# A change to a kernel

A Trainium2 kernel in raw Bass. Each change is traced through the code before it is run; then its result is given, and at the end why.

## The inputs

From the reference program:

~~~python
D_MODEL = 1024
BATCH = 1
SEQ = 256
DEPTH = 1
CHUNK = 64
N_META = 16
META_PAD = (CHUNK - N_META % CHUNK) % CHUNK
RMS_EPS = 1e-6
GLA_HEADS = 4
GLA_DK = D_MODEL // 8
GLA_DV = D_MODEL // 4
GLA_GATE_RANK = 16
GLA_GATE_NORM = 16.0
GLA_QK = GLA_HEADS * GLA_DK
GLA_VW = GLA_HEADS * GLA_DV
SSD_D_INNER = 2 * D_MODEL
SSD_HEADDIM = 64
SSD_HEADS = SSD_D_INNER // SSD_HEADDIM
SSD_GROUPS = 4
SSD_HPG = SSD_HEADS // SSD_GROUPS
SSD_STATE = 128
SSD_CONV = 4
SSD_BC = SSD_GROUPS * SSD_STATE
SSD_XBC = SSD_D_INNER + 2 * SSD_BC
PEER_HEADS = 8
PEER_N_KEYS = 128
PEER_N_EXPERTS = PEER_N_KEYS * PEER_N_KEYS
PEER_KEY_DIM = 256
PEER_HALF = PEER_KEY_DIM // 2
PEER_TOPK = 16
PEER_BLOCK = 256
IN_SPLITS = (GLA_QK, GLA_QK, GLA_VW, GLA_VW, GLA_GATE_RANK, SSD_D_INNER, SSD_XBC, SSD_HEADS, D_MODEL, D_MODEL)
IN_WIDTH = GLA_QK * 2 + GLA_VW * 2 + GLA_GATE_RANK + SSD_D_INNER + SSD_XBC + SSD_HEADS + 2 * D_MODEL
DEPTH_2 = 2
N_A_LAYERS = DEPTH_2 // 2
RET_HEADS = 4
def setup_inputs(seed=0):
    out = dict(first_inputs(seed))
    for name, value in second_inputs(seed + 1).items():
        if name != "x":
            out[name + "_2"] = value
    return out
def setup_inputs(seed=0):
    import zlib
    import numpy as np
    out = dict(_drawn_inputs(seed))
    spreads = {}
    factors = {'ret_norm_post_2': 3.301, 'kv_norm_2': 4.5, 'sb_norm_pre_2': 4.268, 'sb_norm_post_2': 4.96}
    for name, (base, spread) in spreads.items():
        noise = np.random.default_rng([zlib.crc32(name.encode()), seed]).standard_normal(out[name].shape)
        drawn = base * np.exp(spread * noise) if base else spread * noise
        out[name] = __import__('jax').numpy.asarray(drawn.astype(out[name].dtype))
    for name, factor in factors.items():
        out[name] = (out[name] * factor).astype(out[name].dtype)
    return out
~~~

## The kernel

This version passes the check below. Parts that the changes do not touch are left out, as marked.

~~~python
import math
from contextlib import ExitStack
import numpy as np
import concourse.bass as bass
from concourse import mybir
F32 = mybir.dt.float32
F32R = mybir.dt.float32r
U32 = mybir.dt.uint32
ALU = mybir.AluOpType
ACT = mybir.ActivationFunctionType
AX = mybir.AxisListType
D = 1024
NM = 16
TX = 256
T = NM + TX
NTOP = 16
EPS = 1e-6
CH = 1024
NR = 4
NS = 5
AHEAD = 4
XW = 8 * T + 8 * TX
# ... lines 23 to 27 left out
P_LNMIX, P_BGATE, P_GLAN, P_CONVW, P_CONVB, P_DTB, P_ALOG, P_SSDN = 0, 8, 12, 14, 110, 134, 135, 136
P_RPRE, P_KVN, P_SBN, P_FFN, P_FIN, P_GATE2 = 152, 160, 168, 176, 184, 192
NPAR = P_GATE2 + 512
B_FFN, B_FIN, B_RPOST, B_SPOST, B_D = 0, 1024, 2048, 3072, 4096
C_ID, C_SCAN, C_AHEAD, C_IOTA = 0, 128, 128 + 4 * T, 384 + 4 * T
# ... lines 33 to 39 stand in the diff
    out = []
    for which in GATES_XS:
        out.append(("T", "w_in", at[which], 1, 1024))
        at[which] += 128
    return out
def tile_order():
    return [
        ("T", "small", 0, 1, 1024), ("T", "w_in", 512, 4, 1024), ("T", "w_in", 0, 4, 1024), ("T", "w_in", 1024, 8, 1024),
# ... lines 48 to 82 left out
        self.sem, self.count, self.at = sem, 0, {}
    def up(self, *names):
        self.count += 1
        for name in names:
            self.at[name] = self.count
        return self.sem, 1
    def of(self, *names):
        return self.sem, max(self.at[name] for name in names)
# ... lines 91 to 93 left out
    def of(self, *names):
        return self.sem, max(self.at.get(name, 1) for name in names)
# ... lines 96 to 102 left out
        self.engine, self.seen = engine, {}
    def wait_ge(self, sem, value):
        if self.seen.get(sem.name, 0) < value:
            self.seen[sem.name] = value
            self.engine.wait_ge(sem, value)
PAUSE = ("pause",)
# ... lines 109 to 112 left out
        for step in self.steps:
# ... lines 114 to 117 left out
def order_of_work():
    done = set()
    at = {"split": 0, "next": 0, "limit": PEER_END, "bank": 0, "steps": 1, "banks": (0, 1, 2, 3)}
    sides, mid, late, pending, mixed = [], [], [], [], []
    def say(*step):
        done.add(step)
        return step
# ... lines 125 to 134 left out
    def until(*steps):
        while any(x not in done for x in steps):
            assert sides, steps
            yield from side_step()
# ... lines 139 to 242 left out
    def gla_side():
# ... lines 244 to 252 left out
        for _ in range(4):
            yield PAUSE
        for i in range(2):
            yield say("att", i)
            for _ in range(3):
# ... lines 258 to 260 left out
                yield PAUSE
                yield from rows_turned(0)
# ... lines 263 to 268 stand in the diff
            yield say("att_norm", i)
        for _ in range(5):
            yield PAUSE
# ... lines 272 to 286 stand in the diff
    side(gla_side())
    yield say("d_col")
    def silu():
        while late:
            yield say("silu", late.pop())
    def conv(f, i, b):
        yield say("conv", f, i, b)
# ... lines 294 to 302 stand in the diff
            for half in range(2):
                yield say("abs", g, i, half)
# ... lines 305 to 307 left out
        for i in range(2):
            yield say("decay_cb", g, i)
# ... lines 310 to 315 stand in the diff
        yield from decays(0)
    def ssd_side(g):
        for _ in range(5 if g else 8):
# ... lines 319 to 326 left out
        for _ in range(3):
            yield PAUSE
        yield say("ssd_state", g)
        for _ in range(2):
# ... lines 331 to 333 left out
        for i in range(2):
            yield say("ssd_in", g, i)
            yield from ahead.go()
            yield PAUSE
            yield PAUSE
# ... lines 339 to 344 stand in the diff
            yield from ahead.go()
            if not ahead.over:
# ... lines 347 to 351 left out
    def gate_or_x(c, i, b):
# ... lines 353 to 357 left out
        if f >= 8:
            yield from until(("xs_turn", f // 4 - 2, 1))
# ... lines 360 to 364 left out
    yield from stream_T("gx", [(xs if which else gates).pop(0) for which in GATES_XS], gate_or_x)
    yield from silu()
    yield from until(("oT", 1, 1))
    yield from stream_T("ya", range(8), plain("ya"))
    def y_side(g):
        yield say("y_root", g)
# ... lines 371 to 377 stand in the diff
            if j == 1:
                yield PAUSE
        yield PAUSE
    def z(blk, tt, i, b):
        yield say("z_silu", blk, tt, i, b)
        yield from until(("ssd_y", blk, tt))
# ... lines 384 to 388 left out
    yield from until(("yT", 7))
    last = Strand(y_side(3))
    yield from last.go()
    sides.append(last)
    yield say("h_in")
    def mix_all():
        while mixed:
            yield say("mix", mixed.pop(0))
    def mix_side():
        for f in range(4):
            while ("yb", f) not in done:
# ... lines 400 to 402 left out
    def yb(f, i, b):
        yield say("yb_add", f, i, b)
# ... lines 405 to 411 stand in the diff
    yield from side_all()
# ... lines 413 to 422 left out
    def first_half():
        while ("h", 0, 1) not in done:
# ... lines 425 to 436 left out
        for part in range(5):
# ... lines 438 to 477 left out
        before = holds.get(j)
# ... lines 479 to 481 left out
        for _ in range(2):
# ... lines 483 to 503 left out
        for _ in range(4):
# ... lines 505 to 563 left out
    while not tile.over:
# ... lines 565 to 568 left out
    held = []
    def rope(f, i, b):
# ... lines 571 to 576 stand in the diff
            yield say("rope", held.pop(0))
    yield from stream_T("rope", range(16), rope)
# ... lines 579 to 581 left out
    def make(which, upto, *free):
        while turned[which] < upto:
# ... lines 584 to 586 left out
    def ret_side():
        for h in range(4):
            yield say("ret_scores", h)
# ... lines 590 to 595 stand in the diff
                yield say("ret_rows", h, i)
            yield PAUSE
        yield say("ret_root")
        for h in range(4):
            while ("v", 4 + h) not in done:
# ... lines 601 to 632 left out
    def sb_features():
        for k in (3, 1, 2, 4):
            yield say("sb_feature", k, homes[k])
            yield PAUSE
# ... lines 637 to 642 stand in the diff
    yield from stream_T("key", range(8), key)
    yield from side_all()
    def sb_side():
        def gating():
            for h in range(8):
                while ("v2", 4 + h // 2) not in done or ("sb_out", h) not in done:
# ... lines 649 to 652 left out
        while ("query", 0) not in done:
# ... lines 654 to 660 left out
        for h in range(8):
# ... lines 662 to 664 left out
            while h < 7 and ("query", h + 1) not in done:
# ... lines 666 to 671 left out
            for _ in range(2):
                yield from step()
                yield PAUSE
            yield say("sb_sums", h)
            for _ in range(3):
# ... lines 677 to 682 stand in the diff
                yield from step()
                yield PAUSE
        at["steps"] = 3
        for f in range(12):
            while ("sb_gate", f // 2) not in done:
# ... lines 688 to 692 left out
        while not gate.over:
# ... lines 694 to 718 left out
def build(nc, stream, par, rows, con1, con2, xin, xt, meta, subk, peer_uv, out):
    ctx = ExitStack()
    with ctx:
# ... lines 722 to 732 left out
        XH = in_slab("XH", 2 * NS * CH, XW)
        XL = in_slab("XL", 2 * NS * CH + XW, XW)
        C1 = sb("C1", [128, NC1])
        PAR = sb("PAR", [128, NPAR])
        SM = sb("SM", [128, 512])
        AR = sb("AR", [128, ARENA])
        ARR = nc.alloc_sbuf_tensor_at("ARR", [128, ARENA], F32R, offset=nc.sbuf_base - 4 * ARENA)
        ps = [ctx.enter_context(nc.psum_tensor(f"ps{i}", [128, 512], F32)) for i in range(8)]
# ... lines 741 to 748 left out
        XT = place("xt", 11208, 8 + 8 * T)
        XTK = XT[:, 8:8 + 8 * T].rearrange("p (k t) -> p k t", k=8)
        XH0, XL0 = ARR[:, 17872:17872 + 8 * T], ARR[:, 17872 + 8 * T:17872 + 16 * T]
        RBX = place("rbx", 8480, T)
# ... lines 753 to 756 left out
        ss = SM[:, 0:4]
        kT = place("kT", 0, 4 * T).rearrange("p (h t) -> p h t", h=4)
        qT = place("qT", 1088, 1024).rearrange("p (h t) -> p h t", h=4)
        STK = place("STK", 2112, T)
        STN = place("STN", 2384, 384).rearrange("p (i c) -> p i c", i=3)
        vT = place("vT", 2768, 8 * T).rearrange("p (f t) -> p f t", f=8)
# ... lines 763 to 765 left out
        SMT = place("SMT", 8208, T)
        KD = place("KD", 26040, 4 * T).rearrange("p (h t) -> p h t", h=4)
        dts = place("dts", 9568, 6 * T).rearrange("p (j t) -> p j t", j=6)
        vN = place("vN", 11216, 3072).rearrange("p (i v) -> p i v", i=3)
# ... lines 770 to 802 left out
        S = [place(f"S{i}", 8192 + 2048 * i, 2048).rearrange("p (f k) -> p f k", f=16) for i in range(2)]
# ... lines 804 to 853 left out
        RH, SR = SM[:, 20:22], SM[:, 120:122]
# ... lines 855 to 874 left out
        s_x0, s_x1, s_meta, s_con1, s_par, s_d, s_h = (sem(n) for n in ("x0_loaded", "x1_loaded", "meta_loaded", "con1_loaded", "par_loaded",
# ... lines 876 to 885 left out
        def tensor_program(pe, hi, lo, prod, side, act, dve, pool):
# ... lines 887 to 893 left out
            def bank(b):
                if free.get(b):
                    on.wait_ge(*free[b])
            def features(key, at, stride=TX, xh=XH, xl=XL):
                offset = at if isinstance(at, list) else [at + stride * k for k in range(16)]
                return lambda k, t0, n: (xh[:, offset[k] + t0:offset[k] + t0 + n], xl[:, offset[k] + t0:offset[k] + t0 + n], dve.of((key, k)))
# ... lines 900 to 906 stand in the diff
                      "query": features("xsb", 8 * TX), "v2": features("xkv", 0), "sg": features("xsb", 8 * TX), "y2": from_wide}
            consumer = {}
            def columns_of(what, i):
                n = i - LAST["small"]
                if what == "qkv":
                    return (NM, TX) if 5 <= n < 9 else (0, T)
                if what == "conv":
                    return 0, T
                if what == "gx":
                    return (0, T) if GATES_XS[i - LAST["bc"] - 1] else (NM, TX)
                return 0, TX
            for step, *at in order_of_work():
# ... lines 919 to 929 left out
                elif step == "T":
# ... lines 931 to 934 left out
                    if i == 0:
# ... lines 936 to 940 left out
                        for j in (k - 2,) if k < 7 else (5, 6, 7):
                            if j >= 0:
                                _, low, ready = moving[what](j, t0, n)
# ... lines 944 to 969 left out
                elif step == "N":
                    what, i, b, tt, k, last, ends = at
                    xh, xl, ready = moving[what](k, 128 * tt + (NM if what in ("g", "z") else 0), 128)
                    ws = slice(k % 2 * 512, k % 2 * 512 + 512)
# ... lines 974 to 978 left out
                    if ends:
# ... lines 980 to 986 stand in the diff
                        b = 4 + h
                        bank(b)
                        pe.matmul(ps[b][:, 0:T], PAR[32:48, P_GATE2 + h * 128:P_GATE2 + h * 128 + 128], SMT[32:48, :], start=True,
# ... lines 990 to 1179 left out
                elif step == "gather":
                    m, j, _ = at
# ... lines 1182 to 1200 left out
                elif step == "tile_turn":
                    k, _ = at
# ... lines 1203 to 1322 left out
        def scalar_program(a, hi, lo, prod, side, act, dve, pool):
            on = Passed(a)
            slot_of, fence, exp_and_ln = {}, None, False
            def root(name, ss):
                on.wait_ge(*dve.of(("inverse", name)))
                a.activation(SM[0:ss.shape[0], 464:464 + ss.shape[1]], ss, ACT.Sqrt).then_inc(*act.up(("sqrt", name)))
            for step, *at in order_of_work():
                if step == "begin":
                    on.wait_ge(*dve.of("sm_zero"))
                    a.activation(ss[:, 3:4], ss[:, 3:4], ACT.Sqrt).then_inc(*act.up())
                elif step == "raw_x":
                    k, = at
                    t = slice(k * T, k * T + T)
                    on.wait_ge(s_xt[k // 4], 16)
                    on.wait_ge(s_xt[0], 16)
                    a.activation(XH0[:, t], XTK[:, k, :], ACT.Copy, scale=XT[:, k:k + 1]).then_inc(*act.up(("raw_x", k)))
                elif step == "x_roots":
                    on.wait_ge(s_x0, 16)
                    on.wait_ge(*act.now())
                    a.activation(junk[:, 0, :], HX[:, 0, :], ACT.Square, accum_out=ss[:, 0:1]).then_inc(*act.up())
                    on.wait_ge(s_meta, 16)
                    on.wait_ge(*act.now())
                    a.activation(junk[0:16, 0, :], HX[0:16, 2, :], ACT.Square, accum_out=ss[0:16, 2:3]).then_inc(*act.up("x_squares"))
                    root("x", ss[:, 0:3])
# ... lines 1347 to 1356 stand in the diff
                        on.wait_ge(s_extra[i], 16)
                    else:
# ... lines 1359 to 1364 left out
                    a.activation(whi[i % NS][:, :], src, ACT.Copy).then_inc(*hi.up(i))
                elif step == "fence":
# ... lines 1367 to 1375 stand in the diff
                    a.activation(GE[:, :, :], GE[:, :, :], ACT.Exp, scale=-1.0).then_inc(*act.up())
                    on.wait_ge(*act.now())
                    a.activation(GE[:, :, :], GE[:, :, :], ACT.Ln, bias=1.0).then_inc(*act.up("gate_ln"))
                elif step == "gate_scan":
                    on.wait_ge(*dve.of("gate_scan"))
                    a.activation(GX[:, :, :], GG[:, :, :], ACT.Exp, scale=1.0 / 16).then_inc(*act.up("eG"))
                    a.activation(GE[:, :, :], GG[:, :, :], ACT.Exp, scale=-1.0 / 16).then_inc(*act.up("eGn"))
                elif step == "kd":
                    on.wait_ge(*dve.of("kd_diff"))
                    a.activation(KD[:, :, :], KD[:, :, :], ACT.Exp, scale=1.0 / 16).then_inc(*act.up("kd_exp"))
                elif step == "dt_exp":
                    on.wait_ge(*dve.of("dt_abs"))
                    a.activation(de, de, ACT.Exp, scale=-1.0).then_inc(*act.up("dt_exp"))
                    on.wait_ge(s_par, 32)
                    a.activation(SM[W, 8:9], PAR[W, P_ALOG:P_ALOG + 1], ACT.Exp).then_inc(*act.up("a_exp"))
# ... lines 1391 to 1394 left out
                elif step == "g":
                    blk, tt, i, b = at
                    on.wait_ge(*prod.of((i, tt)))
                    a.activation(SG[:, tt, blk * 512:blk * 512 + 512], ps[b][:, :], ACT.Silu, scale=ss[:, tt:tt + 1]).then_inc(*act.up(("g", blk, tt)))
                elif step == "nat":
                    i, = at
# ... lines 1401 to 1407 stand in the diff
                    i, hp = at
                    if i == 2:
                        on.wait_ge(*side.of(("gla_state", i, hp)))
                        a.copy(SGLA[:, 2 * hp:2 * hp + 2, :], ps[7][:, :].rearrange("p (h v) -> p h v", h=2)).then_inc(*act.up(("gla_state", i, hp)))
                elif step == "att":
                    i, = at
                    full = ps[4][:, :].rearrange("p (h t) -> p h t", h=4)
                    on.wait_ge(*side.of(("att", i)))
                    on.wait_ge(*dve.of("att_zero"))
                    a.copy(attS[TOP, i, :, :], full[TOP, :, :]).then_inc(*act.up())
                    a.copy(attS[LOW, i, :, 64:128], full[LOW, :, 64:128]).then_inc(*act.up(("att", i)))
                elif step == "att_squares":
                    i, = at
                    on.wait_ge(*side.of(("att_out", i)))
                    if i:
                        on.wait_ge(*side.of(("oT", 0, 1)))
# ... lines 1424 to 1431 left out
                elif step == "oT":
                    i, g = at
                    on.wait_ge(*side.of(("oT", i, g)))
                    a.activation(XH[:, 8 * T:].rearrange("p (j g t) -> p j g t", g=2, t=TX)[:, :, g, 128 * i:128 * i + 128],
                                 ps[4 + 3 * g][:, :].rearrange("p (j t) -> p j t", j=4), ACT.Copy,
                                 scale=par_(P_GLAN + g)).then_inc(*act.up(("oT", i, g)))
# ... lines 1438 to 1514 left out
                elif step == "h_turn":
# ... lines 1516 to 1518 left out
                    a.activation(XH[:, TX * k:TX * k + TX], ps[k % 4 + 4 * (1 - k // 4)][:, 0:TX], ACT.Copy,
                                 scale=par_(P_FFN + k)).then_inc(*act.up(("h_turn", k)))
# ... lines 1521 to 1541 left out
                elif step == "top":
                    n, part = at
# ... lines 1544 to 1560 left out
                elif step == "tile_turn":
# ... lines 1562 to 1564 left out
                    a.activation(XH[:, TX * k:TX * k + TX], ps[4 + k if k < 4 else k - 4][:, 0:TX], ACT.Copy,
                                 scale=SM[:, 32 + k:33 + k]).then_inc(*act.up(("tile_turn", k)))
# ... lines 1567 to 1587 left out
                elif step == "vg":
# ... lines 1589 to 1591 left out
                    if blk < 4:
                        a.activation(VN[:, tt, 512 * blk:512 * blk + 512], ps[b][:, :], ACT.Copy,
                                     scale=SR[:, tt:tt + 1]).then_inc(*act.up(("vg", blk, tt)))
                    else:
                        a.activation(SGR[:, tt, 512 * (blk - 4):512 * (blk - 4) + 512], ps[b][:, :], ACT.Silu,
                                     scale=SR[:, tt:tt + 1]).then_inc(*act.up(("vg", blk, tt)))
# ... lines 1598 to 1612 left out
                elif step in ("ret_x", "sb_x"):
                    f = at[0]
                    h, _, c = wide_home(step[:-2], f)
# ... lines 1616 to 1639 left out
                elif step == "sb_feature":
                    k, b = at
                    on.wait_ge(*dve.of(("xkv", k)))
                    a.activation(XH[:, 8 * TX + TX * k:8 * TX + TX * k + TX], ps[b][:, 0:256], ACT.Copy,
                                 scale=par_(P_SBN + k)).then_inc(*act.up(("xsb", k)))
# ... lines 1645 to 1688 left out
                elif step == "sb_out":
                    h, = at
                    on.wait_ge(*side.of(("sb_out", h)))
                    a.copy(ON[:, :, 256 * h:256 * h + 256], ps[4 + 2 * (h % 2)][:, :].rearrange("p (i c) -> p i c", i=2)).then_inc(
                        *act.up(("sb_out", h)))
                elif step == "sb_post":
                    root("sb_y", SM[:, 24:26])
# ... lines 1696 to 1706 stand in the diff
                v.tensor_tensor(sq, y, y, ALU.mult).then_inc(*dve.up())
                on.wait_ge(*dve.now())
                v.tensor_tensor(sq, sq, w, ALU.mult).then_inc(*dve.up())
                on.wait_ge(*dve.now())
                v.tensor_scalar(sq, sq, -0.5, 1.5, ALU.mult, ALU.add).then_inc(*dve.up())
                on.wait_ge(*dve.now())
                v.tensor_tensor(sq, sq, y, ALU.mult).then_inc(*dve.up(("root", name)))
            def diagonals(name, dst, scale):
                on.wait_ge(*dve.now())
                v.tensor_scalar(dst[:, 0, :], ident, scale[:, 0:1], None, ALU.mult).then_inc(*dve.up())
                v.tensor_scalar(dst[:, 1, :], ident, scale[:, 1:2], None, ALU.mult).then_inc(*dve.up(name))
# ... lines 1718 to 1746 left out
            for step, *at in order_of_work():
# ... lines 1748 to 1750 left out
                elif step == "raw_x":
                    k, = at
                    t = slice(k * T, k * T + T)
                    on.wait_ge(*act.of(("raw_x", k)))
                    v.scalar_tensor_tensor(XL0[:, t], XTK[:, k, :], XT[:, k:k + 1], XH0[:, t].bitcast(F32), ALU.mult,
                                           ALU.subtract).then_inc(*dve.up(("raw_x", k)))
                elif step == "x_roots":
                    on.wait_ge(s_x1, 16)
                    on.wait_ge(*dve.of("sm_zero"))
                    v.tensor_tensor_reduce(junk[:, 1, :], HX[:, 1, :], HX[:, 1, :], 1.0, 0.0, ALU.mult, ALU.add, ss[:, 1:2]).then_inc(*dve.up())
                    on.wait_ge(*act.of("x_squares"))
                    root("x", ss[:, 0:3], D)
                    on.wait_ge(*dve.now())
                    on.wait_ge(s_con1, 16)
# ... lines 1765 to 1791 stand in the diff
                    on.wait_ge(*hi.of(i))
                    v.tensor_tensor(wlo[i % NS][:, :], src, whi[i % NS][:, :].bitcast(F32), ALU.subtract).then_inc(*lo.up(i))
                elif step == "gate_sums":
                    on.wait_ge(s_par, 32)
# ... lines 1796 to 1798 left out
                elif step == "gate_soft":
# ... lines 1800 to 1802 left out
                    v.scalar_tensor_tensor(GX[:, :, :], GX[:, :, :], 0.0, GE[:, :, :], ALU.min, ALU.subtract).then_inc(*dve.up())
# ... lines 1804 to 1807 left out
                elif step == "kd_diff":
                    on.wait_ge(*dve.now())
                    v.tensor_tensor(KD[:, :, 0:16], GG[:, :, 15:16].broadcast_to([128, 4, 16]), GG[:, :, 0:16], ALU.subtract).then_inc(*dve.up())
                    for h in range(4):
                        gx = GG[:, h, 16:T].rearrange("p (c t) -> p c t", c=4)
                        v.tensor_tensor(KD[:, h, 16:T].rearrange("p (c t) -> p c t", c=4), gx[:, :, 63:64].broadcast_to([128, 4, 64]), gx,
                                        ALU.subtract).then_inc(*dve.up("kd_diff"))
# ... lines 1815 to 1864 left out
                elif step == "to_end":
                    on.wait_ge(*dve.now())
                    v.tensor_tensor(de[:, 0:16], STK[W, 15:16].broadcast_to([32, 16]), STK[W, 0:16], ALU.subtract).then_inc(*dve.up())
                    ax = STK[W, 16:T].rearrange("p (i t) -> p i t", i=2)
                    v.tensor_tensor(de[:, 16:T].rearrange("p (i t) -> p i t", i=2), ax[:, :, 127:128].broadcast_to([32, 2, 128]), ax,
                                    ALU.subtract).then_inc(*dve.up("to_end"))
# ... lines 1871 to 1874 left out
                elif step == "decay_row":
                    v.tensor_scalar(SM[W, 32:64], C1[W, C_ID:C_ID + 32], dq[:, 143:144], None, ALU.mult).then_inc(*dve.up())
# ... lines 1877 to 1883 left out
                    v.tensor_tensor(SM[:, 324:356], STN[:, 2, 96:128], STN[:, 2, 32:64], ALU.mult).then_inc(*dve.up("first_end"))
# ... lines 1885 to 1891 stand in the diff
                        on.wait_ge(*side.of(("gla_state", i, hp)))
                        on.wait_ge(*act.of(("gla_state", 2, 1)))
                        for h in (2 * hp, 2 * hp + 1):
                            v.scalar_tensor_tensor(SGLA[:, h, :], SGLA[:, h, :], SM[:, 320 + h:321 + h],
# ... lines 1896 to 1903 stand in the diff
                elif step == "kEn":
                    on.wait_ge(*act.of("eGn"))
                    v.tensor_tensor(kEn[:, :, :], kT[:, :, X], GE[:, :, X], ALU.mult).then_inc(*dve.up())
                elif step == "qEn":
                    v.tensor_tensor(qEn[:, :, :], qT[:, :, :], GE[:, :, X], ALU.mult).then_inc(*dve.up())
                elif step == "kE":
                    v.tensor_tensor(kE[:, :, :], kT[:, :, X], GX[:, :, X], ALU.mult).then_inc(*dve.up("kE"))
# ... lines 1911 to 1916 left out
                elif step == "att":
                    i, = at
                    part = ps[7][:, 0:256].rearrange("p (h t) -> p h t", h=4)
                    mask = C1[:, C_AHEAD:C_AHEAD + 256].bitcast(U32).rearrange("p (h t) -> p h t", h=4)
                    on.wait_ge(*act.of(("att", i)))
                    v.copy_predicated(attS[TOP, i, :, 0:64], mask[TOP, :, :], part[TOP, :, :]).then_inc(*dve.up())
                    v.copy_predicated(attS[LOW, i, :, 64:128], mask[LOW, :, :], part[LOW, :, :]).then_inc(*dve.up(("att", i)))
# ... lines 1924 to 1930 stand in the diff
                        c = slice(h * 256, h * 256 + 256)
                        v.scalar_tensor_tensor(oN[:, c], ps[5 + h // 2][:, (h % 2) * 256:(h % 2) * 256 + 256], SM[:, 16 + h:17 + h],
                                               SG[:, i, c], ALU.mult, ALU.mult).then_inc(*dve.up(("att_norm", i)))
                elif step == "oT":
                    i, g = at
                    place_of = lambda ap: ap[:, 8 * T:].rearrange("p (j g t) -> p j g t", g=2, t=TX)[:, :, g, 128 * i:128 * i + 128]
                    on.wait_ge(*act.of(("oT", i, g)))
                    v.scalar_tensor_tensor(place_of(XL), ps[4 + 3 * g][:, :].rearrange("p (j t) -> p j t", j=4), par_(P_GLAN + g),
                                           place_of(XH).bitcast(F32), ALU.mult, ALU.subtract).then_inc(
                                               *dve.up(("oT", i, g), *[("o_x", k) for k in range(8)]))
# ... lines 1941 to 2049 left out
                elif step == "top":
                    n, part = at
# ... lines 2052 to 2091 left out
                elif step == "gather":
                    m, j, _ = at
# ... lines 2094 to 2122 left out
                elif step == "tile_turn":
                    k, _ = at
                    t = slice(TX * k, TX * k + TX)
                    on.wait_ge(*act.of(("tile_turn", k)))
                    v.scalar_tensor_tensor(XL[:, t], ps[4 + k if k < 4 else k - 4][:, 0:TX], SM[:, 32 + k:33 + k], XH[:, t].bitcast(F32),
                                           ALU.mult, ALU.subtract).then_inc(*dve.up(("tile_turn", k)))
# ... lines 2129 to 2134 left out
                elif step == "mid_roots":
# ... lines 2136 to 2141 left out
                    v.tensor_scalar(w1, SM[:, 16:18], 1.0 / D, EPS, ALU.mult, ALU.add).then_inc(*dve.up())
# ... lines 2143 to 2146 left out
                    on.wait_ge(*dve.now())
                    v.tensor_scalar(w2, rr, 1.0 / D, EPS, ALU.mult, ALU.add).then_inc(*dve.up())
# ... lines 2149 to 2158 stand in the diff
                        c = slice(256 * j, 256 * j + 256)
                        v.tensor_tensor(CS[:, c], CS[:, c], ps[6][:, 0:256], ALU.mult).then_inc(*dve.up("tables"))
                elif step == "rope":
# ... lines 2162 to 2171 left out
                    v.tensor_tensor(y1, y1, t1, ALU.subtract).then_inc(*dve.up())
# ... lines 2173 to 2224 left out
                elif step == "y_home":
# ... lines 2226 to 2228 left out
                    v.scalar_tensor_tensor(XL[:, t], ps[b][:, 0:256], par_(P_KVN + k), XH[:, t].bitcast(F32), ALU.mult, ALU.subtract).then_inc(
                        *dve.up(("xkv", k)))
                elif step == "sb_feature":
                    k, b = at
                    t = slice(8 * TX + TX * k, 8 * TX + TX * k + TX)
                    on.wait_ge(*act.of(("xsb", k)))
                    v.scalar_tensor_tensor(XL[:, t], ps[b][:, 0:256], par_(P_SBN + k), XH[:, t].bitcast(F32), ALU.mult, ALU.subtract).then_inc(
                        *dve.up(("xsb", k)))
                elif step == "ret_post":
                    on.wait_ge(*side.of("h_home"))
                    for half in range(2):
                        for i in range(2):
                            c = slice(512 * half, 512 * half + 512)
                            v.scalar_tensor_tensor(H[:, i, c], YR[:, i, c], SM[:, 24 + i:25 + i], H[:, i, c], ALU.mult, ALU.add).then_inc(
                                *dve.up(("ret_post", half, i)))
# ... lines 2244 to 2254 stand in the diff
                    f, i, b = at
                    on.wait_ge(*prod.of((i, 1)))
                    on.wait_ge(*dve.of("spread_roots"))
                    v.scalar_tensor_tensor(QS[:, f, :], ps[b][:, 0:TX], 128.0 ** -0.5, RB, ALU.mult, ALU.mult).then_inc(*dve.up(("query", f)))
                elif step == "two_keys":
# ... lines 2260 to 2262 left out
                    on.wait_ge(*dve.of("spread_roots"))
# ... lines 2264 to 2324 left out
        def sync_program(sp, hi, lo, prod, side, act, dve, pool):
            on = Passed(sp)
            held = None
            def load(n):
                if n < len(IN_RING):
# ... lines 2330 to 2333 left out
                    sp.dma_start(raw[n % NR][:, :], stream[IN_RING[n]]).then_inc(s_raw[n % NR], 16)
            uses = {}
            for step, *at in order_of_work():
                if step == "begin":
                    half = 8 + 4 * T
                    load(0)
                    sp.dma_start(XT[:, 0:half], xt[:, 0:half]).then_inc(s_xt[0], 16)
                    sp.dma_start(XT[:, half:8 + 8 * T], xt[:, half:8 + 8 * T]).then_inc(s_xt[1], 16)
                    load(1)
                    sp.dma_start(HX[:, 0, :], x_tiles[:, 0, :]).then_inc(s_x0, 16)
                    load(2)
                    sp.dma_start(HX[:, 1, :], x_tiles[:, 1, :]).then_inc(s_x1, 16)
# ... lines 2346 to 2357 stand in the diff
                    sp.dma_start(extra[i], stream[i]).then_inc(s_extra[i], 16)
                elif step == "decay":
                    on.wait_ge(*dve.of("stack"))
                    sp.dma_start(scr.rearrange("i r t -> r i t"), STK[W, 16:T].rearrange("p (i t) -> p i t", i=2)).then_inc(s_scr, 16)
                elif step == "d_col":
                    on.wait_ge(*dve.of("sm_zero"))
                    sp.dma_start(SM[:, 480:512], rows[0:1, B_D:B_D + 32].broadcast_to([128, 32])).then_inc(s_d, 16)
# ... lines 2365 to 2371 stand in the diff
                        src = scr[i, 8 * g:8 * g + 8, :].rearrange("r t -> (r t)").unsqueeze(0).broadcast_to([128, 1024])
                        sp.dma_start(M[:, g % 2, i, :, :].rearrange("p r t -> p (r t)"), src).then_inc(s_bc[g % 2], 16)
                elif step == "h_in":
                    on.wait_ge(*side.of(("xs_turn", 3, 1)))
                    sp.dma_start(H[:, :, :], x_tiles).then_inc(s_h, 16)
                elif step == "gain_in":
                    on.wait_ge(*dve.of(("yb", 7)))
                    sp.dma_start(GW, rows[0:1, B_FFN:B_FFN + 1024].broadcast_to([128, 1024])).then_inc(s_rows, 16)
                    on.wait_ge(*dve.of(("mix", 7)))
                    sp.dma_start(SUBK, subk).then_inc(s_subk, 16)
                elif step == "gather":
                    m, j, _ = at
# ... lines 2384 to 2388 left out
                elif step == "tables_in":
                    on.wait_ge(*side.of(("scores", 15)))
                    sp.dma_start(CS, con2[:, E_COS:E_COS + 512]).then_inc(s_cs, 16)
                    on.wait_ge(*dve.of(("picks", 15)))
                    sp.dma_start(gfin, rows[0:1, B_FIN:B_FIN + 1024].broadcast_to([128, 1024])).then_inc(s_rows, 16)
# ... lines 2394 to 2425 left out
def lay_stream(inp):
# ... lines 2427 to 2430 left out
    small = np.zeros((1024, 128), np.float32)
# ... lines 2432 to 2488 left out
        at = E_RET + 384 * h
# ... lines 2490 to 2523 left out
~~~

## The check

Each version is built for the chip and then run in the instruction-level simulator with its race detector on. The run must end, and the outputs must be finite and agree with the reference within bounds. A version can fail by a data race, a semaphore race, a deadlock, NaN or inf, wrong values, a read of memory that it has not written, or a refusal by the build. The simulator fills memory that was never written with NaN and refuses most reads of bytes that still belong to an earlier tile.

## Change 1, to the kernel above

~~~diff
--- before.py
+++ after.py
@@ -33,7 +33,7 @@
 NC1 = C_IOTA + 16
 E_COS, E_SIN, E_RET, E_NTRI, E_NONE, E_STRICT, E_LIM = 0, 256, 512, 2048, 2176, 2304, 2432
 NC2 = 2560
-RESCALED_AT = {"k2": (0,), "k3": (1,), "q0": (2, 3), "q1": (4,), "q2": (5,), "q3": (6,), "v0": (7,)}
+RESCALED_FROM = 3
 GATES_XS = [0] * 6 + [1, 0] * 10 + [1] * 6
 def gates_and_xs():
     at = [8240, 5136]
@@ -263,6 +263,8 @@
             yield say("att_out", i)
             if i == 0:
                 yield from state_update(0)
+            else:
+                yield say("load_bc", 0)
             yield PAUSE
             yield say("att_squares", i)
             yield PAUSE
@@ -272,15 +274,18 @@
         yield from rows_turned(1)
     unscaled = []
     def qkv(c, i, b):
-        unscaled.append((c, i, b))
+        if c == "small":
+            unscaled.append((c, i, b))
+        else:
+            yield say("qkv", c, i, b)
         if c == "k1":
             yield say("spread_x")
-        if c not in ("small", "k0"):
-            while unscaled:
-                yield say("qkv", *unscaled.pop(0))
-        for k in RESCALED_AT.get(c, ()):
-            yield say("rescaled_x", k)
-        if c == "q1":
+            yield say("qkv", *unscaled.pop())
+        n = i - RESCALED_FROM
+        for k, part in ((n - 2, "low_x"), (n - 1, "high_x"), (n, "scaled_x")):
+            if 0 <= k < 8:
+                yield say(part, k)
+        if c == "k3":
             side(gates_side())
     yield from stream_T("qkv", ["small"] + [f"k{h}" for h in range(4)] + [f"q{h}" for h in range(4)] + [f"v{f}" for f in range(8)], qkv)
     yield from stream_N("g", 2, 8, plain("g"))
@@ -294,9 +299,6 @@
         yield from silu()
         late.append(f)
     def decays(g):
-        yield say("load_bc", g)
-        yield PAUSE
-        yield PAUSE
         yield say("cb", g)
         yield PAUSE
         for i in range(2):
@@ -310,6 +312,7 @@
             yield PAUSE
     def first_side():
         yield say("cbm_zero")
+        yield say("load_bc", 1)
         for i in (2, 0, 1):
             yield say("bn", i)
             yield PAUSE
@@ -339,6 +342,8 @@
             yield from ahead.go()
             yield PAUSE
             yield say("ssd_y", g, i)
+            if i and g < 2:
+                yield say("load_bc", g + 2)
             yield from ahead.go()
             yield PAUSE
         while not ahead.over:
@@ -371,7 +376,7 @@
         yield PAUSE
         while g > 1 and "z" not in done:
             yield PAUSE
-        for _ in range(3):
+        for _ in range(5 if g == 1 else 3):
             yield PAUSE
         for j in range(4):
             yield say("yT", 4 * g + j)
@@ -405,7 +410,7 @@
         done.add(("yb", f))
         mixed.append(f)
     def y_ready(f):
-        yield from until(("yT", f))
+        yield from until(("yT", f if f < 8 else min(15, f + 4)))
     side(mix_side())
     at["steps"] = 2
     yield from stream_T("yb", range(8), yb, kt=16, ready=y_ready)
@@ -571,6 +576,8 @@
         yield say("rx", f, i, b)
         if f % 2:
             held.append(f)
+        if f == 1:
+            yield say("table_diagonals")
         if f == 3:
             yield say("tables")
         while f >= 3 and held:
@@ -590,6 +597,7 @@
             yield PAUSE
             while ("v", h) not in done:
                 yield PAUSE
+            yield PAUSE
             yield say("ret_out", h)
             for i in range(2):
                 yield PAUSE
@@ -637,6 +645,8 @@
             yield PAUSE
     def key(f, i, b):
         yield say("key", f, i, b)
+        if f == 6:
+            yield say("root_diagonals")
         if f == 7:
             yield say("spread_roots")
     side(sb_features())
@@ -677,6 +687,8 @@
                 yield from step()
                 yield PAUSE
             while ("v2", h // 2) not in done:
+                yield PAUSE
+            if h == 0:
                 yield PAUSE
             yield say("sb_out", h)
             for _ in range(2):
@@ -900,7 +912,7 @@
             def from_wide(k, t0, n):
                 xh, xl, c = wide_home("sb", k)
                 return xh[:, c + t0:c + t0 + n], xl[:, c + t0:c + t0 + n], dve.of(("sb_x", k))
-            x, raw_x = features("rescaled_x", 0, T), features("raw_x", 0, T, XH0, XL0)
+            x, raw_x = features("low_x", 0, T), features("raw_x", 0, T, XH0, XL0)
             moving = {"qkv": raw_x, "g": raw_x, "conv": x, "gx": x, "z": x, "ya": features("o_x", 8 * T), "yb": features("yT", y_at),
                       "out": features("mix", 0, TX, MXH, MXL), "pq": features("h_turn", 0), "rope": features("tile_turn", 0),
                       "vg": features("tile_turn", 0), "y1": features("ret_x", ret_at), "key": features("xkv", 0),
@@ -980,7 +992,7 @@
                         m.then_inc(*prod.up((i, tt)))
                 elif step == "qkv":
                     c, i, b = at
-                    free[b] = act.of(c) if c[0] == "v" else dve.of(c)
+                    free[b] = dve.of(c) if c == "small" else act.of(c)
                 elif step == "gate_sums":
                     on.wait_ge(*dve.of("small"))
                     for h in range(4):
@@ -1347,10 +1359,10 @@
                 elif step == "spread_x":
                     on.wait_ge(*side.of("spread_x"))
                     a.copy(RBX, ps[4][:, 0:T]).then_inc(*act.up("spread_x"))
-                elif step == "rescaled_x":
+                elif step == "high_x":
                     k, = at
                     on.wait_ge(*dve.of(("scaled_x", k)))
-                    a.activation(XH[:, k * T:k * T + T], XTK[:, k, :], ACT.Copy, scale=XT[:, k:k + 1]).then_inc(*act.up(("rescaled_x", k)))
+                    a.activation(XH[:, k * T:k * T + T], XTK[:, k, :], ACT.Copy, scale=XT[:, k:k + 1]).then_inc(*act.up(("high_x", k)))
                 elif step == "split":
                     i, = at
                     if i in extra:
@@ -1367,9 +1379,13 @@
                     fence = side.of(("sum", at[0]))
                 elif step == "qkv":
                     c, i, b = at
-                    if c[0] == "v":
+                    if c != "small":
+                        n = int(c[1:])
                         on.wait_ge(*prod.of((i, 1)))
-                        a.copy(vT[:, int(c[1:]), :], ps[b][:, 0:T]).then_inc(*act.up(c))
+                        if c[0] == "q":
+                            a.mul(qT[:, n, :], ps[b][:, 0:TX], 128.0 ** -0.5).then_inc(*act.up(c))
+                        else:
+                            a.copy((kT if c[0] == "k" else vT)[:, n, :], ps[b][:, 0:T]).then_inc(*act.up(c))
                 elif step == "gate_soft":
                     a.preload_act_table_set(EXP_AND_LN)
                     on.wait_ge(*dve.of("gate_abs"))
@@ -1401,7 +1417,8 @@
                     for g in (0, 2) if i != 1 else (0,):
                         on.wait_ge(*side.of(("nat", i, g)))
                         if g == 0:
-                            a.activation(vN[:, i, 0:512], ps[4][:, :], ACT.Copy, scale=ss[:, i:i + 1]).then_inc(*act.up(("nat", i, 0)))
+                            on.wait_ge(*dve.of("x_scales"))
+                            a.activation(vN[:, i, 0:512], ps[4][:, :], ACT.Copy, scale=SM[:, 404 + i:405 + i]).then_inc(*act.up(("nat", i, 0)))
                         else:
                             a.copy(kdN[:, i // 2, :], ps[6][:, :]).then_inc(*act.up(("nat", i, 2)))
                 elif step == "gla_state":
@@ -1696,11 +1713,11 @@
         def vector_program(v, hi, lo, prod, side, act, dve, pool):
             on = Passed(v)
             slot_of, landed, uses = {}, {}, {}
-            def root(name, sq, n):
+            def root(name, sq, n, eps=EPS):
                 w, y = SM[0:sq.shape[0], 440:440 + sq.shape[1]], SM[0:sq.shape[0], 464:464 + sq.shape[1]]
                 if n:
                     on.wait_ge(*dve.now())
-                    v.tensor_scalar(w, sq, 1.0 / n, EPS, ALU.mult, ALU.add).then_inc(*dve.up())
+                    v.tensor_scalar(w, sq, 1.0 / n, eps, ALU.mult, ALU.add).then_inc(*dve.up())
                 on.wait_ge(*dve.now())
                 v.reciprocal(sq, w).then_inc(*dve.up(("inverse", name)))
                 on.wait_ge(*act.of(("sqrt", name)))
@@ -1765,27 +1782,25 @@
                     v.tensor_scalar(RD[0:16, 0:16], C1[0:16, C_ID:C_ID + 16], ss[0:16, 2:3], None, ALU.mult).then_inc(*dve.up())
                     for i in range(2):
                         v.tensor_scalar(RD[:, 16 + 128 * i:144 + 128 * i], ident, ss[:, i:i + 1], None, ALU.mult).then_inc(*dve.up("x_diagonals"))
+                    v.tensor_tensor(SM[:, 404:407], ss[:, 0:3], ss[:, 0:3], ALU.mult).then_inc(*dve.up("x_scales"))
+                    v.tensor_scalar(SM[:, 400:402], SM[:, 440:442], EPS, None, ALU.mult).then_inc(*dve.up("x_eps"))
                 elif step == "qkv":
                     c, i, b = at
-                    n = int(c[1:]) if c != "small" else 0
-                    if c[0] != "v":
+                    if c == "small":
                         on.wait_ge(*prod.of((i, 1)))
                         on.wait_ge(*act.of("spread_x"))
-                        if c == "small":
-                            v.tensor_tensor(SMT, ps[b][:, 0:T], RBX, ALU.mult).then_inc(*dve.up(c))
-                        elif c[0] == "k":
-                            v.tensor_tensor(kT[:, n, :], ps[b][:, 0:T], RBX, ALU.mult).then_inc(*dve.up(c))
-                        else:
-                            v.scalar_tensor_tensor(qT[:, n, :], ps[b][:, 0:TX], 128.0 ** -0.5, RBX[:, NM:T], ALU.mult, ALU.mult).then_inc(*dve.up(c))
-                elif step == "rescaled_x":
+                        v.tensor_tensor(SMT, ps[b][:, 0:T], RBX, ALU.mult).then_inc(*dve.up(c))
+                elif step == "scaled_x":
                     k, = at
-                    t = slice(k * T, k * T + T)
                     on.wait_ge(*dve.of(("raw_x", k)))
                     on.wait_ge(*act.of("spread_x"))
                     v.tensor_tensor(XTK[:, k, :], XTK[:, k, :], RBX, ALU.mult).then_inc(*dve.up(("scaled_x", k)))
-                    on.wait_ge(*act.of(("rescaled_x", k)))
+                elif step == "low_x":
+                    k, = at
+                    t = slice(k * T, k * T + T)
+                    on.wait_ge(*act.of(("high_x", k)))
                     v.scalar_tensor_tensor(XL[:, t], XTK[:, k, :], XT[:, k:k + 1], XH[:, t].bitcast(F32), ALU.mult,
-                                           ALU.subtract).then_inc(*dve.up(("rescaled_x", k)))
+                                           ALU.subtract).then_inc(*dve.up(("low_x", k)))
                 elif step == "split":
                     i, = at
                     src = extra[i] if i in extra else raw[RING_AT[i] % NR][:, :]
@@ -1885,7 +1900,7 @@
                 elif step == "nat":
                     i, = at
                     on.wait_ge(*side.of(("nat", i, 1)))
-                    v.tensor_scalar(vN[:, i, 512:1024], ps[5][:, :], ss[:, i:i + 1], None, ALU.mult).then_inc(*dve.up(("nat", i, 1)))
+                    v.tensor_scalar(vN[:, i, 512:1024], ps[5][:, :], SM[:, 404 + i:405 + i], None, ALU.mult).then_inc(*dve.up(("nat", i, 1)))
                 elif step == "gla_state":
                     i, hp = at
                     if i == 0:
@@ -1896,8 +1911,7 @@
                                                    ps[7][:, (h % 2) * 256:(h % 2) * 256 + 256], ALU.mult, ALU.add).then_inc(
                                                        *dve.up(("gla_state", i, hp)))
                 elif step == "qS":
-                    on.wait_ge(*dve.of("q3"))
-                    on.wait_ge(*act.of("eG"))
+                    on.wait_ge(*act.of("q3", "eG"))
                     on.wait_ge(*side.of(("nat", 1, 1)))
                     v.tensor_tensor(chunked(qS[:, :, :], 0), chunked(qT[:, :, :], 0), chunked(GX[:, :, X], 0), ALU.mult).then_inc(*dve.up())
                     v.tensor_tensor(qE1[:, :, :, :], chunked(qT[:, :, :], 1), chunked(GX[:, :, X], 1), ALU.mult).then_inc(*dve.up("qE1"))
@@ -1924,7 +1938,7 @@
                 elif step == "att_norm":
                     i, = at
                     on.wait_ge(*act.of(("att_squares", i)))
-                    root(("att", i), SM[:, 16:20], 256)
+                    root(("att", i), SM[:, 16:20], 256, SM[:, 400 + i:401 + i])
                     on.wait_ge(*act.of(("g", 1, i)))
                     on.wait_ge(*dve.now())
                     for h in range(4):
@@ -2149,10 +2163,11 @@
                     root("mid", SM[:, 16:20], None)
                     on.wait_ge(*dve.now())
                     v.tensor_tensor(rr, SM[:, 16:18], r2, ALU.mult).then_inc(*dve.up("mid_roots"))
-                elif step == "tables":
+                elif step == "table_diagonals":
                     diagonals("table_diagonals", DN, SM[:, 20:22])
                     on.wait_ge(*act.of("tile_squares"))
                     v.memset(J[:, 0:128], 1.0).then_inc(*dve.up("table_roots"))
+                elif step == "tables":
                     on.wait_ge(*side.of("tables"))
                     on.wait_ge(s_cs, 16)
                     for j in range(2):
@@ -2244,11 +2259,12 @@
                     on.wait_ge(*act.of("h2_squares"))
                     v.tensor_tensor(RH, RH, SM[:, 22:24], ALU.add).then_inc(*dve.up())
                     root("h2", RH, D)
-                elif step == "spread_roots":
+                elif step == "root_diagonals":
                     on.wait_ge(*side.of(("y_home", 7)))
                     diagonals("root_diagonals", DN, RH)
                     on.wait_ge(*act.of("h2_squares"))
                     v.memset(J2[:, 0:128], 1.0).then_inc(*dve.up("root_ones"))
+                elif step == "spread_roots":
                     on.wait_ge(*side.of("spread_roots"))
                     v.tensor_copy(RB, ps[6][:, 0:256]).then_inc(*dve.up("spread_roots"))
                 elif step == "query_scale":
@@ -2346,12 +2362,13 @@
                     sp.dma_start(HX[0:16, 2, :], meta).then_inc(s_meta, 16)
                     sp.dma_start(C1[:, 0:128], con1[:, 0:128]).then_inc(s_con1, 16)
                     load(3)
-                    sp.dma_start(PAR[:, :], par).then_inc(s_par, 16)
-                    sp.dma_start(C1[:, 128:NC1], con1[:, 128:NC1]).then_inc(s_par, 16)
                 elif step == "split":
                     i, = at
                     if i in RING_AT:
                         load(RING_AT[i] + NR)
+                    if i == 2:
+                        sp.dma_start(PAR[:, :], par).then_inc(s_par, 16)
+                        sp.dma_start(C1[:, 128:NC1], con1[:, 128:NC1]).then_inc(s_par, 16)
                 elif step == "extra":
                     i, = at
                     on.wait_ge(*prod.of((LAST["yb"], 1)))
@@ -2365,7 +2382,7 @@
                 elif step == "load_bc":
                     g, = at
                     on.wait_ge(s_scr, 16)
-                    on.wait_ge(*dve.of(("oT", 1, 1)))
+                    on.wait_ge(*side.of(("att_out", 1)))
                     if g >= 2:
                         on.wait_ge(*side.of(("ssd_y", g - 2, 1)))
                     for i in range(2):
~~~

### Trace

1. Hunks, in order.
   - `RESCALED_FROM = 3` replaces a dict.
   - `load_bc 0` moves into `gla_side` after `att_out 1`.
   - `qkv` steps are emitted at once except `small`. The rescale splits into `scaled_x`, `high_x` and `low_x`, and `gates_side` starts at k3.
   - `decays` loses its load and two pauses. `load_bc 1` goes to `first_side`, and loads 2 and 3 follow `ssd_y`.
   - A pause count and `y_ready` change.
   - `table_diagonals` and `root_diagonals` split from their steps. Two more pauses appear.
   - PE: the ready name becomes `low_x`, and `free[b]` changes.
   - ACT: copies of k and q, and the scale of `nat`.
   - DVE: `eps` operand, SM 400:402 and 404:407, `qS` wait.
   - SP: PAR and the rest of C1 move to split 2, and the `load_bc` wait changes.

2. Rescale pipeline, with `i` = 0 for small, taken from `tile_order`. k0..k3 are 1..4, q 5..8, v 9..16.
   - At i=3, n=0: `scaled_x 0`. At i=4: `high_x 0`, `scaled_x 1`. At i=5: `low_x 0`, `high_x 1`, `scaled_x 2`.
   - Last: n=7 at i=10 (v1) scales k=7, and `low_x 7` comes at i=12 (v3). All eight fall before the 17 tiles end.
   - `spread_x` is said at i=2, before the first `scaled_x`.

3. Is the in-place product on XTK ordered?
   - `scaled_x` waits `dve.of(("raw_x", k))`, and that instruction waited for ACT's `raw_x`, so both old readers are done.
   - ACT `high_x` waits `("scaled_x", k)`, and DVE `low_x` waits `("high_x", k)`. RAW and WAR are closed.
   - The PE reads through `features("low_x", 0, T)`, whose increment carries that name. Each wait points to an earlier step, so no cycle forms.

4. XT occupies 11208..13392 and vN 11216..14288. Can `nat` overwrite XTK while `low_x 7`, now later, still reads it?
   - `nat` on ACT waits `side` and `x_scales`, neither of which names `low_x`.
   - `side(gla_side())` is registered only after the g stream. By then PE has consumed weight tiles beyond i=16.
   - With NS = 5 slots, those tiles' `lo` splits come on DVE after `low_x 7` at i=12. The vector queue is strict FIFO, so the PE's use of those tiles carries the order into `side`.

5. Bank of `small`: it is held until k1. With four stream banks, small, k0, k1, k2 take one each and k3 returns to the bank of `small`.
   - The PE sets `free[b] = dve.of(c)` for small at k1, before k3 begins.
   - For k, q and v, `free[b] = act.of(c)` names the new copies.
   - `gate_sums` waits `dve.of("small")`, which itself waited for ACT's read of ps[4].

6. kT and qT change writer from DVE to ACT. Do the DVE readers still have waits?
   - `kEn` waits `act.of("eGn")`. `gates_side` is registered after the k3 copy is said, so eGn is behind k0..k3 on the FIFO ACT queue. `kd_exp` has the same position.
   - `qS` waits `act.of("q3", "eG")`, the maximum of the two, covering q0..q3.
   - `qEn` reads qT with no wait of its own. It needs `qS` earlier in DVE order or eGn behind q3; the step order there is left out. The old code likewise had only the q3 wait in `qS` as a printed cover for the same-engine read.

7. ACT now writes kT for k0 before `spread_x`; the removed DVE form waited for it. Could kT or qT (0..2112) lie over RD or HX? Their placements are left out, so this stays unseen.

8. Algebra of the unscaled k, q and v, with r = rsqrt(w).
   - v is multiplied by `SM[:, 404 + i]` = r², which supplies both k's and v's factors per source token. That covers states and scores alike, since both multiply vN.
   - q lacks r for its own token, so o' = o/r. Then o/sqrt(ms(o)+eps) = o'/sqrt(ms(o')+eps/r²), and eps/r² = w·EPS.
   - `SM[:, 400:402]` = `SM[:, 440:442]` · EPS, and `root` leaves mean+EPS unchanged in 440. The values agree.
   - The gates use SMT, which keeps its RBX factor.
   - Column 2 rows 16 and up hold finite 1/EPS at most, because ss was zeroed.

9. Operands: `tensor_scalar` with immediate 1/256 and a [128,1] fp32 pointer is legal; the Trainium skill's VectorE page allows an immediate or a [P,1] operand as the scalar.
   - `x_scales` and `x_eps` follow `on.wait_ge(*dve.now())`, so ss and w have landed.
   - ACT waits `x_scales`; `att_norm` reads 400 after `dve.now()`.
   - Other users of columns 400..406 are not printed. Those printed (320:356, 440, 464, 480) miss them.

10. PAR and C1[128:] load later.
    - DVE `gate_sums` and ACT `dt_exp` wait s_par 32, still two increments of 16.
    - PE `gate_sums` reads PAR[32:48] with no s_par wait in its printed lines. `small` does not carry one either, so any cover stands in left-out PE lines, as it had to before.
    - Could a PE wait on s_par hang? SP reaches split 2 after `load(6)` at most, which needs only ACT and DVE splits of slot 2. With NS=5 these do not need PE.

11. `load_bc`: sequence 0, 1, 2, 3, each once. M[:, g % 2] for g=2 waits `ssd_y (0,1)`, after the `abs` and `decay_cb` readers of group 0.
    - Decays of group 2 run ahead during `ssd_side(1)`, after the load was said.
    - The first load now needs only `att_out 1`, not `oT`. Whether M shares bytes with oN or SG is left out.
    - SP waits s_scr, so `decay` must stand earlier; its step is also left out. att_out is said just before, so that wait is backward.

12. `table_diagonals` at f=1 and `root_diagonals` at f=6 precede their second halves at f=3 and f=7 on DVE.
    - The memsets keep their `tile_squares` and `h2_squares` waits, and `tables` still waits side and s_cs.
    - `sb_features` prints no step writing RH. The aliases of DN and J are unseen.

13. `y_ready`: k=8 asks for yT 12, and k≥11 asks for yT 15. `y_side(3)` is registered before and supplies 12..15, so `until` has a side to draw on. The extra pauses only delay.

14. Weighing: no printed line yields a fault. The riskiest new accesses are the early DMA into M, closed by `side.of(("att_out", 1))` only as far as the unseen layout allows, and qEn's read of ACT-written qT, closed by `act.of("q3", "eG")` in `qS`. A race through an unseen alias is the main residue. A pass is forecast.

Verdict before the run: it passes the check (chance of passing: 73 in 100).

### Result

The version failed with a data race.

~~~text
RaceCondition: Single-core race (core 0)
READ(PAR) without proper synchronization with prior op WRITE(PAR) that updates par_loaded to 16, but this READ only waited on par_loaded >= 0. The prior op is SDMA packets on HWDGE queue of SP (qSPDynamicHW) engines 0,1,2,3,4,5,6,7,8,9,10,11,12,13,14,15 (#13 on engine 0).
Prior Instruction I-81 :  SP DMACopy out=[dt.float32@PAR_set:[[704, 128], [1, 704]]] in=[dt.float32@in_par_set:[[704, 128], [1, 704]]] queue=qSPDynamicHW mode=Copy oob_is_err=True cce_op=AluOpType.bypass single_packet=False ant_dge_precooked=True  update:S[par_loaded]+=16
Current Instruction I-779 :  PE Matmult wait:S[act_done]>=15 out=[dt.float32@ps4_set:[[512, 128], [1, 272]]] in=[dt.float32@AR_set+892944:[[27648, 16], [1, 272]], dt.float32@PAR_set+22720:[[704, 16], [1, 128]]] start_tensor_calc=True stop_tensor_calc=True tile_size=(32, 128) tile_position=(32, 0)  update:S[pe_side_done]++1
~~~

## Trying a fix

The message pairs SP's DMA into PAR, which raises `par_loaded` to 16, with a PE matmul into ps4 that has waited for `par_loaded` >= 0 only. Its second operand is 16 rows by 128 columns of PAR: `PAR[32:48, P_GATE2 + h * 128 ...]` in PE's `gate_sums`. Step 10 saw this read and supposed a hidden cover. The change moved the DMA from `begin` to split 2, after that step's load, and started `gates_side` at k3; the old cover was likely a wait on a later weight load. `dve.of("small")` and `act_done` 15 promise nothing about PAR. PE needs its own wait before the read. Both DMAs there share `s_par`, so only 32 proves PAR landed. DVE `gate_sums` and ACT `dt_exp` already wait for 32.

~~~diff
--- before.py
+++ after.py
@@ -995,4 +995,5 @@
                     free[b] = dve.of(c) if c == "small" else act.of(c)
                 elif step == "gate_sums":
+                    on.wait_ge(s_par, 32)
                     on.wait_ge(*dve.of("small"))
                     for h in range(4):
~~~

The count of 32 includes every increment of both DMAs, so PAR is complete before the first gate matmul, and later PE reads follow in queue order. SP issues both at split 2, which needs only earlier splits and the ACT and DVE splits of slot 2 itself, so no cycle is expected. The remaining risk is a fault the race hid: another early reader of PAR or the rest of C1 in left-out lines, or an alias under kT, M or the moved diagonals. Chance of passing: 72 in 100.

The patched version passed the check.

The run confirms that PE's own wait for 32 orders its gate reads behind the DMA; it was not run on a chip. This cures the fault and keeps the change, giving up only a start of the gate matmuls before PAR and the rest of C1 land. Issuing PAR in `begin` again would undo part of it. The old cover by a later load, and the forecast's "needs only earlier splits", rest on left-out lines and were not tested.

## Why change 1 failed

The rule is the Trainium skill's, in its DMA page: a wait for a full completion count orders a read behind a DMA, and a place in the queue does not. Before the change the cover was probably indirect: a full 16 from a later 16-engine load implies that earlier writes landed, and the gates began at q1, tile 6, beyond load 4. A chip is exposed as well. Whether PE would actually get there first was not run.

The trace in hindsight. Step 10 went wrong. It found that "PE `gate_sums` reads PAR[32:48] with no s_par wait in its printed lines", then closed with "any cover stands in left-out PE lines, as it had to before". That assumed that the old cover survived both moves.

The printed code points to an old cover that needed no `s_par` wait, though the lines that would settle it are left out. It depended on where PAR stood among the loads and on how late the gates ran, and the diff moves both. Step 10 asked whether an `s_par` wait could hang, and never which later load proved that PAR had landed. The patched version has that wait and ends.

Step 14's "no printed line yields a fault" and its ranking of an unseen alias as the main residue fall with it.

To carry over. When a DMA is issued later or its reader moved earlier, list each engine that reads the bytes and find the wait that orders its read behind the DMA: its own, or one on another engine's work that itself follows such a wait. Where the cover is only a later load on the same queue, check that this load still comes after the DMA, runs on every DMA engine that the DMA used, and is still awaited in full before the read.
